# A change to a kernel

A Trainium2 kernel in raw Bass. Each change is traced through the code before it is run; then its result is given, and at the end why.

## The inputs

From the reference program:

~~~python
D_MODEL = 1024
BATCH = 1
SEQ = 512
DEPTH = 2
N_MIXERS = 2
N_META = 16
EXPAND = 2
E_POOL = EXPAND * D_MODEL
POOL_WINDOWS = (2, 4, 8, 16)
N_POOL_GROUPS = len(POOL_WINDOWS)
POOL_GROUP_DIM = E_POOL // N_POOL_GROUPS
E_HGRN = EXPAND * D_MODEL
HGRN_HEAD_DIM = 128
N_HGRN_HEADS = E_HGRN // HGRN_HEAD_DIM
CHUNK = 64
PAD_FRONT = (-N_META) % CHUNK
N_POOL_LAYERS = (DEPTH + 1) // 2
N_HGRN_LAYERS = DEPTH // 2
EPS = 1e-6
DEPTH_2 = 1
MLA_HEADS = 8
MLA_Q_RANK = 384
MLA_KV_RANK = 256
MLA_NOPE_DIM = 64
MLA_ROPE_DIM = 32
MLA_V_DIM = 64
MLA_QK_DIM = MLA_NOPE_DIM + MLA_ROPE_DIM
FOX_HEADS = 8
FOX_HEAD_DIM = 64
FOX_WIDTH = FOX_HEADS * FOX_HEAD_DIM
MIX_WIDTH = MLA_HEADS * MLA_V_DIM + FOX_WIDTH
ROPE_THETA = 10000.0
BLOCK_Q = 128
IN_SPLITS = (MLA_Q_RANK, MLA_KV_RANK, MLA_ROPE_DIM, FOX_WIDTH, FOX_WIDTH, FOX_WIDTH, FOX_HEADS)
IN_WIDTH = sum(IN_SPLITS)
PEER_HEADS = 8
N_KEYS = 128
N_EXPERTS = N_KEYS * N_KEYS
PEER_QDIM = 256
PEER_HALF = PEER_QDIM // 2
def setup_inputs(seed=0):
    out = dict(first_inputs(seed))
    for name, value in second_inputs(seed + 1).items():
        if name != "x":
            out[name + "_2"] = value
    return out
def setup_inputs(seed=0):
    import zlib
    import numpy as np
    out = dict(_drawn_inputs(seed))
    spreads = {}
    factors = {'b_ada_2': 5.865,
     'norm1_g_2': 8.0,
     'mla_qa_g_2': 8.0,
     'mla_kva_g_2': 8.0,
     'mla_q_g_2': 8.0,
     'mla_k_g_2': 8.0,
     'fox_q_g_2': 8.0,
     'fox_k_g_2': 8.0,
     'norm2_g_2': 6.728}
    for name, (base, spread) in spreads.items():
        noise = np.random.default_rng([zlib.crc32(name.encode()), seed]).standard_normal(out[name].shape)
        drawn = base * np.exp(spread * noise) if base else spread * noise
        out[name] = __import__('jax').numpy.asarray(drawn.astype(out[name].dtype))
    for name, factor in factors.items():
        out[name] = (out[name] * factor).astype(out[name].dtype)
    return out
~~~

## The kernel

This version passes the check below. Parts that the changes do not touch are left out, as marked.

~~~python
from contextlib import ExitStack
import numpy as np
import concourse.bass as bass
from concourse import mybir
ALU = mybir.AluOpType
ACT = mybir.ActivationFunctionType
F32 = mybir.dt.float32
F32R = mybir.dt.float32r
BF16 = mybir.dt.bfloat16
I32 = mybir.dt.int32
U32 = mybir.dt.uint32
AX_X = mybir.AxisListType.X
ds = bass.ds
P = 128
D = 1024
KC = D // P
SEQ = 512
META = 16
T = META + SEQ
HALF = T // 2
TT = SEQ // P
# ... lines 22 to 27 left out
HEADS = 16
LEVELS = (1, 2, 4, 8, 16, 32, 64)
CHUNKS = [(0, META)] + [(META + P * j, P) for j in range(TT)]
AH = 8
Q_RANK, KV_RANK, NOPE, ROPE, VD = 384, 256, 64, 32, 64
QK = NOPE + ROPE
# ... lines 34 to 43 left out
TOPK = 16
GRP = 2
GT = 64
ROWS = [("norm_w", 16), ("pool_scale", 16), ("hgrn_o_norm", 16), ("hgrn_lb_logits", 32), ("final_norm_w", 8),
        ("norm1_g_2", 8), ("norm2_g_2", 8), ("mla_qa_g_2", 3), ("mla_kva_g_2", 2), ("c_2", 8)]
COL, _n = {}, 0
for _name, _rows in ROWS:
    COL[_name] = _n
# ... lines 52 to 54 left out
class Chain:
    def __init__(self, eng, sem):
        self.eng, self.sem, self.n, self.base = eng, sem, 0, 0
    def link(self, ins):
        ins.then_inc(self.sem, 1)
        self.n += 1
        self.eng.wait_ge(self.sem, self.base + self.n)
    def enter(self, turn, per_turn):
        self.before, self.per_turn = self.base + self.n, per_turn
        self.base, self.n = turn * per_turn + self.before, 0
    def leave(self, turns):
        assert self.n == self.per_turn, (self.sem, self.n)
# ... lines 67 to 72 left out
class Phase:
    def __init__(self, nc, name):
        self.nc, self.name, self.ctx = nc, name, ExitStack()
# ... lines 76 to 80 left out
    def sb(self, name, shape, dt=F32):
        return self.ctx.enter_context(self.nc.sbuf_tensor(f"{self.name}_{name}", shape, dt))
    def ps(self, name, shape, dt=F32):
        return self.ctx.enter_context(self.nc.psum_tensor(f"{self.name}_{name}", shape, dt))
    def sem(self, name):
        sem = self.nc.alloc_semaphore(name=f"{self.name}_{name}")
        used_semaphores.append(sem)
        return sem
# ... lines 89 to 91 left out
class Norm:
    def __init__(self, keep, ph, x, out, gain, tokens, total, sums, rs, shift=None, parts=None,
                 spans=None):
        self.keep, self.x, self.out, self.gain, self.tokens, self.total = keep, x, out, gain, tokens, total
        self.sums, self.shift, self.parts, self.spans = sums, shift, parts, spans or [(0, tokens)]
        self.rs, self.warm = rs, ph.sb("n_warm", [P, 1])
        self.summed, self.rooted, self.own, self.scaled, self.ready, self.low = (
            ph.sem(s) for s in ("n_summed", "n_rooted", "n_own", "n_scaled", "n_ready", "n_low"))
    def pe(self, pe):
        half = self.tokens // 2
        for h in range(2):
            last = pe.matmul(self.sums[:, h, 0:half], self.keep["ones"][:, :], self.total[:, h * half:(h + 1) * half],
                             start=True, stop=True)
        last.then_inc(self.summed, 1)
    def act(self, act):
        act.activation(self.warm[:, :], self.keep["eps"][:, 0:1], ACT.Sqrt)
        act.wait_ge(self.summed, 1)
        act.activation(self.rs[:, :].rearrange("p (h t) -> p h t", h=2), self.sums[:, :, 0:self.tokens // 2], ACT.Sqrt,
                       bias=self.keep["eps"][:, 0:1], scale=1.0 / D).then_inc(self.rooted, 1)
        self.shifts(act, 0)
    def shifts(self, act, span):
        a, b = self.spans[span]
        for c in range(KC):
            act.wait_ge(self.scaled, span * KC + c + 1)
            if self.shift is not None:
                act.activation(self.out[:, c, a:b], self.out[:, c, a:b], ACT.Identity, bias=self.shift(c))\
                   .then_inc(self.ready, 1)
            else:
                act.activation(self.parts[0][:, c], self.out[:, c, :], ACT.Copy).then_inc(self.ready, 1)
    def dve(self, dve, span):
        a, b = self.spans[span]
        dve.wait_ge(self.rooted, 1)
        dve.reciprocal(self.rs[:, a:b], self.rs[:, a:b]).then_inc(self.own, 1)
        dve.wait_ge(self.own, span + 1)
        for c in range(KC):
            dve.scalar_tensor_tensor(out=self.out[:, c, a:b], in0=self.x[:, c, a:b], scalar=self.gain(c),
                                     in1=self.rs[:, a:b], op0=ALU.mult, op1=ALU.mult).then_inc(self.scaled, 1)
    def pool(self, pool):
        if self.parts:
            for c in range(KC):
                pool.wait_ge(self.ready, c + 1)
# ... lines 133 to 187 stand in the diff
    turns = D // P
    nsp = len(spans)
    tokens = spans[-1][0] + spans[-1][1]
    ak = KC // 2
    by_dve = kc * 5 // 8
    nt = len(totals)
    with Phase(nc, name) as ph:
        once = begun and "rl" in begun
        w = [None if early else ph.sb("w0", [P, kc, P])[:, :, :], ph.sb("w1", [P, kc, P])[:, :, :]]
        done = begun["rows"] if begun else 0
        wh = [begun["wh"] if begun and not once else ph.sb("wh0", [P, kc, P], F32R)[:, :, :],
              ph.sb("wh1", [P, kc, P], F32R)[:, :, :]]
        wl = [begun["wl"] if begun and not once else ph.sb("wl0", [P, kc, P], F32R)[:, :, :],
              ph.sb("wl1", [P, kc, P], F32R)[:, :, :]]
        wh0, wl0 = (begun["wh"], begun["wl"]) if once else (wh[0], wl[0])
        rh = begun["rh"] if begun else ph.sb("rh", [P, kc, tokens], F32R)
        rl = begun["rl"] if once else ph.sb("rl", [P, kc, tokens], F32R)
        aw = ph.sb("aw", [P, 2, ak, ADA_COLS if ada else 1])
        acc = ph.sb("acc", [P, 2, ADA_COLS if ada else 1])
        sq = ph.sb("sq", [P, nt, tokens])
        ps = ph.ps("ps", [P, 2, nsp, 512])
        pa = ph.ps("pa", [P, 2, 512])
        w_in = [ph.sem("w_in0"), ph.sem("w_in1")]
        aw_in = [ph.sem("aw_in0"), ph.sem("aw_in1")]
        (summed, taken, wh_done, wl_done, rh_done, rl_done, rl_done2, aw_used, acc_done, a_summed, own, sq_done,
         sq_added) = (
            ph.sem(s) for s in "summed taken wh_done wl_done rh_done rl_done rl_done2 aw_used acc_done a_summed own "
                               "sq_done sq_added".split())
        if early:
            w[0], w_in[0] = early
        if once:
            w_in[0] = begun["loaded"]
        blk = ph.block()
        view = weight.rearrange("(k p) n -> p k n", p=P)
# ... lines 222 to 252 left out
        def _(pe):
            pe.sem_inc(summed, 2)
            def partitions(m, b):
                pe.wait_ge(acc_done, m + 1)
                for c in range(ADA_COLS // P):
                    last = pe.matmul(pa[:, b, c:c + 1], acc[:, b, c * P:(c + 1) * P], keep["ones"][:, 0:1],
                                     start=True, stop=True)
                last.then_inc(a_summed, 1)
            def products(b, k, j, x, y):
                for s, (at, n) in enumerate(spans):
# ... lines 263 to 265 left out
            def step(m, b, i, first):
                pe.wait_ge(taken, (m + 1) * nsp)
                if first:
                    pe.wait_ge(wh_done, 1)
                    for j, (x, y) in enumerate(((wh0, rh), (wl0, rh), (wh0, rl))):
# ... lines 271 to 282 left out
                else:
                    pe.wait_ge(wl_done, m + 3)
                    for k in range(kc):
                        for j, (x, y) in enumerate(((wh[b], rh), (wh[b], rl), (wl[b], rh))):
                            last = products(b, k, j, x, y)
                last.then_inc(summed, 1)
# ... lines 289 to 294 left out
        def _(act):
            def high(m, b, i):
                act.wait_ge(w_in[b], (i + 1) * 16)
                act.wait_ge(summed, m + 1)
                act.activation(wh[b], w[b], ACT.Copy).then_inc(wh_done, 1)
            def squares(m, b):
                for j, (gain, total) in enumerate(totals):
# ... lines 302 to 304 left out
                    act.activation(sq[:, j], target(m), ACT.Square, scale=gain(m) if gain else 1.0)\
# ... lines 306 to 339 left out
        def _(dve):
            ch = Chain(dve, own)
# ... lines 342 to 348 left out
            def add(m, b):
                dve.wait_ge(a_summed, m + 1)
                n = ADA_COLS // P
                to = keep["mod"][:, ds((m + ada[1] * turns) * n, n)]
                dve.tensor_tensor(to, pa[:, b, 0:n], to, ALU.add)
            def add_squares(m):
                for j, (gain, total) in enumerate(totals):
                    dve.wait_ge(sq_done, m * nt + (j + 1))
                    dve.wait_ge(sq_added, m * nt + (j + 1))
                    dve.tensor_tensor(total[:, :], total[:, :], sq[:, j], ALU.add).then_inc(sq_added, 1)
            def step(m, b, i, first):
# ... lines 360 to 373 left out
                dve.wait_ge(summed, m + 3)
# ... lines 375 to 380 left out
            for gain, total in totals:
                dve.memset(total[:, :], 0.0).then_inc(sq_added, 1)
# ... lines 383 to 396 left out
    at = g * 512 + m * P
# ... lines 398 to 401 left out
def pool_phase(nc, io, keep, raw, uh2, ul2, next_w):
# ... lines 403 to 407 left out
    with Phase(nc, "pool") as ph:
# ... lines 409 to 424 left out
        w_in = [ph.sem(f"w_in{b}") for b in range(STAGES)]
        (inv_in, x_in, rows_in, consts_in, cols_in) = (ph.sem(s) for s in "inv_in x_in rows_in consts_in cols_in".split())
        (turned, cols_done, x_taken, squared, sq_added, norm_summed, rooted, rs_done, shifted, exped, next_high,
         wh_done, wl_done, xh_done, xl_done, summed, v_taken, g_taken, g_ready, d_taken, pooled, uh_done, ul_done,
         uh2_done, ul2_done, own) = (
            ph.sem(s) for s in "turned cols_done x_taken squared sq_added norm_summed rooted rs_done shifted exped next_high "
# ... lines 431 to 433 left out
        both = lambda a: a.rearrange("p (h t) -> p h t", h=2)
        hT, cols, total, lb = keep["hT"], keep["cols"], keep["total"], keep["lb"]
# ... lines 436 to 449 left out
        def _(sp):
            for t in range(TT):
                sp.dma_start(x_rows(t), io["x"][0, t * P:(t + 1) * P, :]).then_inc(x_in, 16)
            for to, src in list(row_loads())[1:6]:
                sp.dma_start(to, src).then_inc(rows_in, 16)
# ... lines 455 to 457 left out
            sp.dma_start(inv[:, :, :], io["k_inv_count"].rearrange("(a g) t -> a g t", a=1)
                         .to_broadcast([P, NG, T])).then_inc(inv_in, 16)
# ... lines 460 to 479 left out
        def _(pe):
            ident = keep["ident"]
# ... lines 482 to 488 left out
            for c in range(KC):
                if c == 4:
                    pe.wait_ge(rows_in, 16 * (len(ROWS) + 2))
                    pe.transpose(ps[:, 1, 0, 0:NROWS], prows, ident[0:NROWS, 0:NROWS]).then_inc(turned, 1)
                    pe.transpose(ps[:, 0, 0, 0:48], brows, ident[0:48, 0:48]).then_inc(turned, 1)
# ... lines 494 to 503 left out
            for n, (g, part, m) in enumerate(units):
# ... lines 505 to 520 left out
                else:
# ... lines 522 to 526 left out
                    elif n == 3:
                        pe.wait_ge(rooted, 1)
# ... lines 529 to 531 left out
                last.then_inc(summed, 1)
# ... lines 533 to 540 left out
        def _(act):
            def high(n):
# ... lines 543 to 545 left out
                if n >= 2:
                    act.wait_ge(summed, n - 1)
# ... lines 548 to 551 left out
            for to, src in list(row_loads())[:1] + list(row_loads())[6:]:
                act.dma_start(to, src).then_inc(rows_in, 16)
# ... lines 554 to 557 left out
            for c in range(KC):
# ... lines 559 to 561 left out
                act.activation(xh[:, c], hT[:, c, :], ACT.Copy, scale=gain(c)).then_inc(xh_done, 1)
            high(1)
            for c in range(KC):
# ... lines 565 to 568 left out
                act.activation(sq[:, c % 2], hT[:, c, :], ACT.Square).then_inc(squared, 1)
            high(3)
            act.wait_ge(norm_summed, 1)
            act.activation(both(rs), ps[:, 3, :, 0:HALF], ACT.Sqrt, bias=keep["eps"][:, 0:1], scale=1.0 / D)\
               .then_inc(rooted, 1)
            for n, (g, part, m) in enumerate(units):
                act.wait_ge(summed, n + 1)
# ... lines 576 to 594 left out
        def _(pool):
            gains = keep["gains"]
            col = lambda a: a.rearrange("(p a) -> p a", a=1)
            for c, name, rows in ((G_Q, "mla_q_g_2", QK), (G_K, "mla_k_g_2", QK), (G_BF, "b_f_2", AH)):
                pool.dma_start(gains[0:rows, c:c + 1], col(io[name])).then_inc(cols_in, 16)
            for c, name in ((G_FQ, "fox_q_g_2"), (G_FK, "fox_k_g_2")):
                for r in (0, FD):
                    pool.dma_start(gains[r:r + FD, c:c + 1], col(io[name])).then_inc(cols_in, 16)
# ... lines 603 to 619 left out
        def _(dve):
            ch = Chain(dve, own)
            for c in range(KC):
                if c == 4:
                    dve.wait_ge(turned, 5)
                    dve.tensor_copy(cols[:, :], ps[:, 1, 0, 0:NROWS]).then_inc(cols_done, 1)
# ... lines 626 to 631 left out
                dve.tensor_copy(hT[:, c, META:T], ps[:, 2 + c % 4 // 2, c % 2, :]).then_inc(x_taken, 1)
# ... lines 633 to 652 left out
            dve.wait_ge(rooted, 1)
            dve.reciprocal(rs, rs).then_inc(rs_done, 1)
            dve.wait_ge(rs_done, 1)
            dve.wait_ge(inv_in, 16)
            for g, window in enumerate(WINDOWS):
                for m in range(GC):
                    v = vp[m % 2]
                    dve.wait_ge(summed, 12 * g + m + 1)
# ... lines 661 to 677 left out
                for m in range(GC):
                    n = 12 * g + 4 + m
                    dve.wait_ge(summed, n + 1)
# ... lines 681 to 683 left out
                for m in range(GC):
                    n = 12 * g + 8 + m
                    dve.wait_ge(summed, n + 1)
# ... lines 687 to 705 left out
def hgrn_phase(nc, io, keep, hx, whl, wo, wo_in, og, w, w_in, masks, masks_in, ahead):
# ... lines 707 to 710 left out
    F, Q, GATE, I = range(4)
    PARTS = {Q: 0, F: 1, I: 2, GATE: 3}
    with Phase(nc, "hgrn") as ph:
# ... lines 714 to 733 left out
        (wh_done, wl_done, projected, proj_taken, own, sig_done, f_done, ln_done, k_done, cum_done,
         diff_done, exp_done, kq_done, kdiff_done, eb_done, hats_done, turned, kt_done, sc0_done, sc0_taken,
         sc_done, sc_masked, sc_added, v_turned, vt_done, kv_done, states_done, o_done, sq_done, ss_done,
         root_done, head_done, passed, row_done) = (
            ph.sem(s) for s in (
# ... lines 739 to 742 left out
        norm = Norm(keep, ph, keep["hT"], og[:, HEADS - KC:HEADS, :],
# ... lines 744 to 747 left out
        both = lambda a: a.rearrange("p (h t) -> p h t", h=2)
# ... lines 749 to 791 left out
        def _(pool):
# ... lines 793 to 796 left out
            def levels(n, b, some):
                pool.wait_ge(k_done, n + 1)
                pool.wait_ge(proj_taken, n * 4 + (Q + 1))
                for l in some:
# ... lines 801 to 805 left out
                    e, to = blocks(e_[:, l % 3], d, at), blocks(kq[:, l], d, at)
# ... lines 807 to 824 left out
        def _(act):
# ... lines 826 to 830 left out
            def decays(n, b):
                for l, d in enumerate(LEVELS):
# ... lines 833 to 838 left out
                    act.activation(e[:, :, :d], x[:, :, :d], ACT.Exp, scale=-1.0).then_inc(exp_done, 1)
                act.activation(qh[:, b], b_[:, :], ACT.Exp)
                act.activation(ebe[:, b, :], b_[:, META + P - 1:META + 3 * P:P], ACT.Exp).then_inc(eb_done, 1)
                act.wait_ge(kdiff_done, n + 1)
                act.activation(kh[:, :], kh[:, :], ACT.Exp).then_inc(eb_done, 1)
            def past_o(n, o_):
# ... lines 845 to 850 left out
                act.activation(osq[:, META:], pS[:, 0, :], ACT.Square).then_inc(sq_done, 1)
            def root(n, rs):
                act.wait_ge(ss_done, n + 1)
                act.activation(rs[:, 0:META], pM[:, 0, META:2 * META], ACT.Sqrt, bias=keep["eps"][:, 0:1],
                               scale=1.0 / P)
                act.activation(rs[:, META:], pS[:, 1, :], ACT.Sqrt, bias=keep["eps"][:, 0:1],
                               scale=1.0 / P).then_inc(root_done, 1)
            def step(n, b, ahead):
# ... lines 859 to 861 left out
                if has(n, 0):
                    act.wait_ge(v_turned, n + 1)
                    act.activation(vt[:, 1:, :], pp[:, 1, 0, :].rearrange("p (j v) -> p j v", j=TT), ACT.Copy)
                    act.activation(vt[0:META, 0, :], pp[0:META, 1, 1, 0:P], ACT.Copy).then_inc(vt_done, 1)
# ... lines 866 to 907 left out
        def _(pe):
            def project(n, part, begin=0, end=KC):
# ... lines 910 to 917 left out
                for c in range(begin, end):
                    if isinstance(n, int) and n == 0 and part == F:
                        pe.wait_ge(norm.low, c + 1)
# ... lines 921 to 932 left out
            def squares(n):
                pe.wait_ge(sq_done, n + 1)
                pe.matmul(pM[:, 0, META:2 * META], keep["ones"][:, :], osq[:, 0:META], start=True, stop=True)
                pe.matmul(pS[:, 1, :], keep["ones"][:, :], osq[:, META:], start=True, stop=True).then_inc(ss_done, 1)
            def scores(n, b, l):
# ... lines 938 to 945 left out
                to = bank_of(n, l)
# ... lines 947 to 978 left out
            def mixed(n, b):
# ... lines 980 to 982 left out
                for j in range(TT):
                    t = slice(j * P, (j + 1) * P)
                    pe.matmul(pS[:, 0, t], vt[:, 1 + j, :], sm[:, t], start=True, stop=False)
                    last = pe.matmul(pS[:, 0, t], state[:, j, :], qh[:, b, META + j * P:META + (j + 1) * P],
# ... lines 987 to 1029 left out
            norm.pe(pe)
# ... lines 1031 to 1033 left out
        def _(dve):
            ch = Chain(dve, own)
            lb = keep["lb"]
            c0 = COL["hgrn_o_norm"]
# ... lines 1038 to 1044 left out
            def sums(n):
# ... lines 1046 to 1051 left out
            def difference(n, l):
# ... lines 1053 to 1057 left out
                n_b = (T - at) // (2 * d)
                dve.tensor_tensor(blocks(dif[:, l % 2], d, at), x, x[:, :, d - 1:d].to_broadcast([P, n_b, 2 * d]),
                                  ALU.subtract).then_inc(diff_done, 1)
            def to_end(n):
                if has(n, 1):
                    dve.wait_ge(turned, n)
                end = b_[:, META - 1:META]
                dve.tensor_tensor(kh[:, 0:META], end.to_broadcast([P, META]), b_[:, 0:META], ALU.subtract)
                x = b_[:, META:KT].rearrange("p (j t) -> p j t", t=P)
                dve.tensor_tensor(kh[:, META:].rearrange("p (j t) -> p j t", t=P),
                                  x[:, :, P - 1:P].to_broadcast([P, TT - 1, P]), x, ALU.subtract)\
# ... lines 1069 to 1074 left out
            def mask(n, l):
# ... lines 1076 to 1078 left out
                if l == 0:
                    dve.tensor_tensor(four(sm[:, :]), four(bank_of(n, 0)), masks[:, 0:1, :].to_broadcast([P, TT, P]),
                                      ALU.mult).then_inc(sc_masked, 1)
                    dve.wait_ge(sc_masked, n * NL + 1)
                else:
# ... lines 1084 to 1087 left out
                    dve.tensor_tensor(packed(prod[:, :]), packed(bank_of(n, l)[:, 0:SEQ // 2]),
                                      only.to_broadcast([P, TT, m, d]), ALU.mult).then_inc(sc_masked, 1)
                    dve.wait_ge(sc_masked, n * NL + (l + 1))
                    to = seconds(sm[:, :], d)
                    ch.link(dve.tensor_tensor(to, to, prod[:, :].rearrange("p (m x) -> p m x", x=d), ALU.add))
            def mask_short(n):
                dve.wait_ge(sc0_done, n + 1)
                ch.link(dve.tensor_tensor(s0m[:, :, :], pM[0:META, 1, 0:NL0 * META].rearrange("p (l t) -> p l t", l=NL0),
                                          masks[0:META, 0:NL0, 0:META], ALU.mult))
# ... lines 1097 to 1107 left out
            def scaled(n, o_=o_, rs=rs):
                dve.wait_ge(root_done, n + 1)
                ch.link(dve.reciprocal(rs[:, :], rs[:, :]))
                ch.link(dve.scalar_tensor_tensor(out=rs[:, :], in0=o_[:, :], scalar=keep["cols"][:, ds(n + c0, 1)],
# ... lines 1112 to 1114 left out
            def step(n, b, ahead):
# ... lines 1116 to 1122 left out
                if ahead >= 1:
                    sums(n + 1)
# ... lines 1125 to 1134 left out
                    if kind == "m" and has(n, 0):
                        mask(n, int(l))
                if has(n, 0):
                    dve.sem_inc(sc_added, 1)
                    states(n, b)
                if has(n, 1):
                    scaled(n - 1)
                if ahead >= 1:
                    hats(n + 1, 1 - b)
            dve.sem_inc(head_done, 1)
            norm.dve(dve, 0)
            def last_step(n, b):
                dve.wait_ge(o_done, n)
                mask(n, 0)
                mask(n, 1)
                mask_short(n)
                for l in range(2, NL):
                    mask(n, l)
                dve.sem_inc(sc_added, 1)
                states(n, b)
                scaled(n - 1)
            walk(dve, lambda n, b, ahead: step(n, b, ahead) if ahead else last_step(n, b), ch, 13)
            scaled(HEADS - 1, last_o, last_rs)
def latent_phase(nc, io, keep, hm, la, oT, w, wl, w_in, wl_in, weighted, ahead):
    n_lat = (Q_RANK + KV_RANK) // P
    with Phase(nc, "latent") as ph:
        z, ex, lf, fc = (ph.sb(s, [AH, SEQ]) for s in ("z", "ex", "lf", "fc"))
        ones_row = ph.sb("ones_row", [AH, SEQ])
        pos_i = ph.sb("pos_i", [QK, SEQ], I32)
        ang, turns, red = (ph.sb(s, [QK, SEQ]) for s in ("ang", "turns", "red"))
        inv_freq = ph.sb("inv_freq", [QK, 1])
# ... lines 1166 to 1172 stand in the diff
        @blk.sync
        def _(sp):
            ahead(sp)
            sp.dma_start(pos_i[:, :], io["positions_2"].to_broadcast([QK, SEQ])).then_inc(k_in, 16)
            sp.dma_start(inv_freq[:, :], io["k_inv_freq"]).then_inc(k_in, 16)
            sp.dma_start(la["rot"][:, :], io["k_rot"]).then_inc(k_in, 16)
            sp.dma_start(la["pair"][:, :], io["k_pair"]).then_inc(k_in, 16)
            sp.dma_start(la["causal"][:, :], io["k_causal"]).then_inc(k_in, 16)
            sp.dma_start(la["sel"][:, :], io["k_sel"]).then_inc(k_in, 16)
        @blk.tensor
        def _(pe):
            norm.pe(pe)
            for kind, m in tiles:
                rows = {"f": AH, "k": QK, "l": P}[kind]
                pe.wait_ge(wl_in if kind == "f" else w_in, 16)
                for k in range(KC):
                    if kind == "f":
                        pe.wait_ge(norm.ready, k + 1)
                    lhs = wl[:, k, :] if kind == "f" else \
                        w[:, k, FQ_AT - QK:FQ_AT] if kind == "k" else w[:, k, m * P:(m + 1) * P]
                    last = pe.matmul(pr[0:rows, m, :], lhs, hm[:, k, :], start=k == 0, stop=k == KC - 1)
                last.then_inc(summed, 1)
        @blk.scalar
        def _(act):
            norm.act(act)
            for i, (kind, m) in enumerate(tiles):
                if kind == "f":
                    continue
                act.wait_ge(summed, i + 1)
                if kind == "k":
                    act.activation(la["kpe"][NOPE:QK, :], pr[NOPE:QK, m, :], ACT.Copy)
# ... lines 1204 to 1207 left out
                act.activation(la["lat"][:, m, :], pr[:, m, :], ACT.Copy)
                act.activation(oT[:, m, :], pr[:, m, :], ACT.Square)
                if m == 4:
                    act.wait_ge(z_done, 2)
                    act.activation(ex[:, :], ex[:, :], ACT.Exp, scale=-1.0).then_inc(ex_done, 1)
                    act.wait_ge(ex_done, 1)
                    act.activation(ex[:, :], ex[:, :], ACT.Ln, bias=1.0).then_inc(ln_done, 1)
        @blk.vector
        def _(dve):
            ch = Chain(dve, own)
            L, F = la["left"], la["right"]
            norm.dve(dve)
# ... lines 1220 to 1226 left out
            ch.link(dve.tensor_scalar(gains[0:QK, G_Q:G_Q + 1], gains[0:QK, G_Q:G_Q + 1], float(QK) ** -0.5, None, ALU.mult))
            ch.link(dve.tensor_scalar(gains[:, G_FQ:G_FQ + 1], gains[:, G_FQ:G_FQ + 1], float(FD) ** -0.5, None, ALU.mult))
            dve.wait_ge(summed, 1)
            ch.link(dve.tensor_scalar(z[:, :], pr[0:AH, 6, :], gains[0:AH, G_BF:G_BF + 1], None, ALU.add))
# ... lines 1231 to 1249 left out
            norm.residual(dve)
# ... lines 1251 to 1257 left out
def attention_phase(nc, io, keep, la, hm, oT, wm, wkv, wf, wm_in, wf_in):
    with Phase(nc, "attn") as ph:
        U, N = 2 * TT, AH
        mla = [p % 2 == 1 for p in range(N)]
        raw, sq = ph.sb("raw", [P, 4, SEQ]), ph.sb("sq", [P, 4, SEQ])
        rs, rsq = ph.sb("rs", [P, 2, SEQ]), ph.sb("rsq", [P, 2, TT])
        fraw, fsq, frs = (ph.sb(s, [P, 2, SEQ]) for s in ("fraw", "fsq", "frs"))
        turn, cos = ph.sb("turn", [P, 2, QK]), ph.sb("cos", [P, 2, SEQ])
        qk, fq, fk = ph.sb("qk", [P, 4, SEQ]), ph.sb("fq", [P, 2, SEQ]), ph.sb("fk", [P, 2, SEQ])
        ident, causal = ph.sb("ident", [P, P], F32R), ph.sb("causal", [P, P], F32R)
        tmp = ph.sb("tmp", [P, SEQ])
        v = ph.sb("v", [P, 2, TT, P])
        pr_, pT = ph.sb("p", [P, 3, SEQ]), ph.sb("pT", [P, 2, SEQ])
        nm, sums = ph.sb("nm", [P, U]), ph.sb("sums", [P, U])
        pr = ph.ps("pr", [P, 3, 512])
# ... lines 1273 to 1275 left out
        (filled, a_taken, v_taken, squared, fsquared, fnrm_done, qk_done, own, s_done, nm_done, e_done, p_done,
         t_done, pt_done, o_taken, right_done, pv_done, kpe_done, cos_done, gain_done, lat_summed, lat_rooted, lat_done, consts_done) = (
            ph.sem(s) for s in ("filled a_taken v_taken squared fsquared fnrm_done qk_done own s_done nm_done e_done "
# ... lines 1279 to 1281 left out
        gains, cols = keep["gains"], keep["cols"]
# ... lines 1283 to 1285 left out
        M_SLOTS = [[("raw", 0), ("raw", 2)], [("raw", 1), ("raw", 3), ("rot", 0)], [("ones", r) for r in order],
                   [("v", 0)], [("rot", 2)], [], [("rot", 1)], [("rot", 3)]]
        M_DVE = [[], [("rot", 0)], [], [("norm", 0), ("norm", 1), ("norm", 2)], [("rot", 2)], [("norm", 3)], [("rot", 1)],
                 [("rot", 3)]]
        F_SLOTS = [[("raw", 0)], [("raw", 1)], [("ones", 0), ("ones", 1)], [("v", 0)], [("v", 1)], [("v", 2)], [("v", 3)], []]
# ... lines 1291 to 1294 left out
        place = {e: g for g, e in enumerate(seq)}
        by_act = {e: i for i, e in enumerate(e for e in seq if e[1] != "rot")}
        by_dve = {e: i for i, e in enumerate(e for e in seq if e[1] == "rot")}
# ... lines 1298 to 1301 left out
        def bank(e):
            return pr[:, place[e] % 3, :]
# ... lines 1304 to 1309 left out
        def _(sp):
            for p in range(2, N):
# ... lines 1312 to 1318 left out
                else:
                    sp.wait_ge(filled, place[p - 2, "v", 0] + 1)
                    view = io["w_in_2"].rearrange("(k p) n -> p k n", p=P)
                    for m, at in enumerate((FQ_AT, FK_AT, FV_AT)):
                        sp.dma_start(wf[:, m], view[:, :, at + i * P:at + (i + 1) * P]).then_inc(wf_in, 16)
        @blk.tensor
        def _(pe):
            def fill(e):
# ... lines 1327 to 1329 left out
                to = bank(e)
                if g >= 3 and (kind != "v" or r == 0):
                    pe.wait_ge(*taken(seq[g - 3]))
                if mla[p] and kind == "raw":
# ... lines 1334 to 1338 left out
                    for c in range(n_k):
                        lhs = wm[:, c, r * QK:(r + 1) * QK] if r < 2 else wkv[:, c, (r - 2) * P:(r - 2) * P + NOPE]
                        last = pe.matmul(to[0:m, :], lhs, la["lat"][:, c if r < 2 else 3 + c, :],
                                         start=c == 0, stop=c == n_k - 1)
                elif kind == "raw":
                    if r == 0:
                        pe.wait_ge(wf_in, (i + 1) * 48)
                    for c in range(KC):
                        last = pe.matmul(to, wf[:, r, c, :], hm[:, c, :], start=c == 0, stop=c == KC - 1)
# ... lines 1348 to 1435 left out
        def _(pool):
            for p in range(N):
                i = p // 2
                if not mla[p]:
                    for r in range(2):
                        pool.wait_ge(*taken((p, "raw", r)))
                        if i:
                            pool.wait_ge(filled, place[p - 2, "ones", r] + 1)
                        pool.tensor_tensor(fsq[:, r, :], fraw[:, r, :], fraw[:, r, :], ALU.mult).then_inc(fsquared, 1)
                    continue
                for r in order:
                    pool.wait_ge(*taken((p, "raw", r)))
                    if i:
                        pool.wait_ge(filled, place[p - 2, "ones", r] + 1)
# ... lines 1450 to 1455 left out
        def _(act):
            def take(e):
# ... lines 1458 to 1478 left out
                else:
                    ins = act.activation(rs[0:QK, r - 2, :], src[0:QK, :], ACT.Sqrt, bias=keep["eps"][0:QK, 0:1],
                                         scale=1.0 / QK)
# ... lines 1482 to 1486 left out
            def exps(g):
# ... lines 1488 to 1490 left out
                scale = rsq[:, u // TT, g % TT:g % TT + 1] if mla[g // U] else 1.0
# ... lines 1492 to 1494 left out
                act.activation(pr_[:, g % 3, 0:n], pS[:, g % 3, 0:n], ACT.Exp, bias=nm[:, u:u + 1], scale=scale,
                               accum_out=sums[:, u:u + 1]).then_inc(e_done, 1)
# ... lines 1497 to 1519 left out
            for i, g in enumerate((G_Q, G_K)):
                gain = gains[0:QK, g:g + 1]
                act.activation(turn[0:QK, i, :], la["rot"][:, :], ACT.Copy, scale=gain).then_inc(gain_done, 1)
                act.activation(cos[0:QK, i, :], la["cos"][:, :], ACT.Copy, scale=gain).then_inc(gain_done, 1)
# ... lines 1524 to 1527 left out
        def _(dve):
            ch = Chain(dve, own)
            def entries(p, slot):
                i = p // 2
                for kind, r in (M_DVE if mla[p] else F_DVE)[slot]:
# ... lines 1533 to 1537 left out
                    elif kind == "norm" and mla[p]:
                        dve.wait_ge(*taken((p, "ones", r)))
                        root = rsq[:, r, :] if r < 2 else rs[0:QK, r - 2, :]
                        ch.link(dve.reciprocal(root, root))
                    elif kind in ("low", "high"):
                        dve.wait_ge(*taken((p, "ones", r)))
# ... lines 1544 to 1560 left out
            def largest(g):
# ... lines 1562 to 1564 left out
                to = nm[:, u:u + 1]
# ... lines 1566 to 1571 left out
            def scaled(g):
# ... lines 1573 to 1589 left out
            dve.tensor_copy(ident[:, :], keep["ident"][:, :]).then_inc(consts_done, 1)
# ... lines 1591 to 1599 left out
def peer_phase(nc, io, keep, h2, out, w, w_in, load):
# ... lines 1601 to 1605 left out
    UNITS = TT * PH
    AHEAD = 2
    with Phase(nc, "peer") as ph:
# ... lines 1609 to 1617 left out
        at = ph.sb("at", [P, 2, TOPK], U32)
# ... lines 1619 to 1622 left out
        ex, total = ph.sb("ex", [P, UNITS, TOPK]), ph.sb("total", [P, UNITS])
# ... lines 1624 to 1631 left out
        py = ph.ps("py", [P, D])
# ... lines 1633 to 1635 left out
        uv_in = [ph.sem(f"uv_in{b}") for b in range(DEPTH)]
        (k_in, sk_in, projected, q_taken, scored, c_taken, searched, own, hit_in, hit_out, idx_done, top_done, ex_done,
         h_turned, dotted, gelu_done, w_done, diag_done, v_used, v_added, x_turned, x_taken, scaled, y_taken,
         stored0, stored1) = (
            ph.sem(s) for s in "k_in sk_in projected q_taken scored c_taken searched own hit_in hit_out idx_done top_done ex_done "
# ... lines 1641 to 1643 left out
        norm = Norm(keep, ph, keep["xT"], h2,
# ... lines 1645 to 1652 left out
        xT, mod, ident = keep["xT"], keep["mod"], keep["ident"]
# ... lines 1654 to 1697 left out
        def _(dve):
            low = -3.0e38
            noted = [0]
            def note(ins):
                ins.then_inc(own, 1)
                noted[0] += 1
            def need():
                dve.wait_ge(own, noted[0])
            def route(r, piece):
# ... lines 1707 to 1756 left out
                elif piece == 10:
                    need()
                    where = atf[:, :, :].rearrange("p j (a k) -> p j a k", a=1).to_broadcast([P, 2, TOPK, TOPK])
                    dve.tensor_tensor(hit[:, r % 2], where,
                                      place[:, :, :].rearrange("p (j a) k -> p j a k", j=1)
                                      .to_broadcast([P, 2, TOPK, TOPK]), ALU.is_equal).then_inc(hit_in, 1)
# ... lines 1763 to 1799 left out
            def add(n):
# ... lines 1801 to 1804 left out
                if n % (PH * TOPK) == SHARE - 1:
                    if n >= SHARE:
                        dve.wait_ge(scaled, 2 * (s // PH))
# ... lines 1808 to 1812 left out
            def store(t):
# ... lines 1814 to 1818 left out
                dve.tensor_tensor(rows[:, t % 2, :], py[:, :], running[:, :], ALU.add).then_inc(scaled, 1)
                dve.wait_ge(scaled, 2 * t + 1)
                dve.tensor_tensor(rows[:, t % 2, :], rows[:, t % 2, :], g2[:, :], ALU.mult).then_inc(scaled, 1)
                dve.wait_ge(scaled, 2 * t + 2)
# ... lines 1823 to 1855 left out
        def _(act):
# ... lines 1857 to 1869 left out
            def exps(r):
                act.wait_ge(top_done, r + 1)
                act.activation(ex[:, r, :], top[:, r % 2, :], ACT.Exp, bias=ntop[:, r % 2, :],
                               accum_out=total[:, r:r + 1]).then_inc(ex_done, 1)
# ... lines 1874 to 1919 left out
        def _(pe):
# ... lines 1921 to 1928 left out
            def project(n, j, span):
# ... lines 1930 to 1935 left out
                for half in range(2) if j is None else (j,):
                    to = pQ[:, half * P:(half + 1) * P] if j is None else pQ[:, a:b]
                    for c in range(KC):
                        if i == 0 and half == 0:
                            pe.wait_ge(norm.ready, c + 1)
                        if i == 2:
                            pe.wait_ge(norm.ready, KC + c + 1)
# ... lines 1943 to 2033 left out
def program(nc, io, out, debug=None, stop=99):
    with Phase(nc, "keep") as ph:
        keep = {
            "ident": ph.sb("ident", [P, P]), "ones": ph.sb("ones", [P, P]), "eps": ph.sb("eps", [P, 1]),
            "gains": ph.sb("gains", [P, 5]), "cols": ph.sb("cols", [P, NROWS]), "mod": ph.sb("mod", [P, 48]),
            "lb": ph.sb("lb", [P, 2, EC]), "silu_c": ph.sb("silu_c", [P, KC]), "xT": ph.sb("xT", [P, KC, SEQ]), "total": ph.sb("total", [P, T]),
        }
        nc_keep[0] = keep
        cols = keep["cols"]
        def col(name, at=0):
            return lambda c: cols[:, COL[name] + at + c:COL[name] + at + c + 1]
        def show(name, ap):
            if debug and name in debug:
                with Phase(nc, "show_" + name) as q:
                    shown = q.sem("shown")
# ... lines 2049 to 2053 left out
        xT, mod = keep["xT"], keep["mod"]
        with Phase(nc, "first") as ph0:
            hT = keep["hT"] = ph0.sb("hT", [P, KC, T])
# ... lines 2057 to 2060 left out
            total, weighted = keep["total"], ph0.sb("weighted", [P, T])
            def rows(m):
                return hT[:, ds(m, 1), :].rearrange("p a t -> p (a t)")
            with Phase(nc, "p1") as ph1:
# ... lines 2065 to 2069 left out
                begun = {"rows": EC, "rh": uh2, "rl": ul2, "wh": first_w[0], "wl": first_w[1],
                         "loaded": ph1.sem("w0_in"), "source": view[:, :, 0:P]}
# ... lines 2072 to 2078 left out
            with Phase(nc, "p2") as ph2:
                og = ph2.sb("og", [P, HEADS, T])
                wo, wo_in = ph2.sb("wo", [P, EC, P]), ph2.sem("wo_in")
                hx, whl = ph2.sb("hx", [P, 2 * KC, T], F32R), ph2.sb("whl", [P, 2, EC, P], F32R)
                with Phase(nc, "p2n") as ph2n:
                    w, masks = ph2n.sb("w", [P, 2, KC, P]), ph2n.sb("masks", [P, 1 + len(LEVELS), P])
                    w_in, masks_in = [ph2n.sem("w_in0"), ph2n.sem("w_in1")], ph2n.sem("masks_in")
# ... lines 2086 to 2103 left out
            with Phase(nc, "p3") as ph3:
                hm = ph3.sb("hm", [P, KC, SEQ])
# ... lines 2106 to 2110 left out
                wo2, wo2_in = ph3.sb("wo2", [P, KC, P]), ph3.sem("wo2_in")
                with Phase(nc, "p3a") as ph3a:
                    wm, wkv = ph3a.sb("wm", [P, 3, 2 * QK]), ph3a.sb("wkv", [P, 2, 4 * FD])
                    wf = ph3a.sb("wf", [P, 3, KC, P])
                    wm_in, wf_in = ph3a.sem("wm_in"), ph3a.sem("wf_in")
                    with Phase(nc, "p3l") as ph3l:
                        w, wl = ph3l.sb("w", [P, KC, FQ_AT]), ph3l.sb("wl", [P, KC, AH])
                        w_in, wl_in = ph3l.sem("w_in"), ph3l.sem("wl_in")
# ... lines 2119 to 2144 left out
        with Phase(nc, "p4") as ph4:
            h2 = ph4.sb("h2", [P, KC, SEQ])
            w = ph4.sb("w", [P, 2, KC, 2 * P])
            w_in = [ph4.sem("w_in0"), ph4.sem("w_in1")]
# ... lines 2149 to 2167 left out
~~~

## The check

Each version is built for the chip and then run in the instruction-level simulator with its race detector on. The run must end, and the outputs must be finite and agree with the reference within bounds. A version can fail by a data race, a semaphore race, a deadlock, NaN or inf, wrong values, a read of memory that it has not written, or a refusal by the build. The simulator fills memory that was never written with NaN and refuses most reads of bytes that still belong to an earlier tile.

## Change 1, to the kernel above

~~~diff
--- before.py
+++ after.py
@@ -133,55 +133,67 @@
                 pool.tensor_tensor(self.parts[1][:, c], self.out[:, c, :], self.parts[0][:, c].bitcast(F32), ALU.subtract)\
                     .then_inc(self.low, 1)
 class NormPair:
-    def __init__(self, keep, ph, h, x, out, total, weighted, sums):
-        self.keep, self.h, self.x, self.out, self.total, self.weighted, self.sums = keep, h, x, out, total, weighted, sums
-        self.ra, self.rb, self.rab = (ph.sb(s, [P, SEQ]) for s in ("n_ra", "n_rb", "n_rab"))
+    def __init__(self, keep, ph, h, x, out, total, weighted, sums, rab, ra):
+        self.keep, self.h, self.x, self.out, self.total, self.weighted = keep, h, x, out, total, weighted
+        self.sums, self.rab, self.ra = sums, rab, ra
+        self.roots = ph.sb("n_roots", [P, 3, TT])
         self.gains, self.warm = ph.sb("n_gains", [P, KC]), ph.sb("n_warm", [P, 1])
-        self.summed, self.rooted, self.own, self.scaled, self.ready = (
-            ph.sem(s) for s in ("n_summed", "n_rooted", "n_own", "n_scaled", "n_ready"))
+        self.summed, self.rooted, self.own, self.scaled, self.ready, self.spread_done = (
+            ph.sem(s) for s in ("n_summed", "n_rooted", "n_own", "n_scaled", "n_ready", "n_spread"))
         at = COL["final_norm_w"]
         self.weight = keep["cols"][:, at:at + KC]
     def pe(self, pe):
-        for j, t in enumerate((self.total, self.weighted)):
-            pe.matmul(self.sums[:, j, :], self.keep["ones"][:, :], t[:, META:T], start=True, stop=True)\
-              .then_inc(self.summed, 1)
+        for i, t in enumerate((self.total, self.weighted)):
+            for j in range(TT):
+                last = pe.matmul(self.sums[:, i, j:j + 1], t[:, META + j * P:META + (j + 1) * P],
+                                 self.keep["ones"][:, 0:1], start=True, stop=True)
+            last.then_inc(self.summed, 1)
+        for i, to in ((2, self.rab), (0, self.ra)):
+            pe.wait_ge(self.scaled, 2)
+            for j in range(TT):
+                last = pe.matmul(to[:, j * P:(j + 1) * P], self.roots[:, i, j:j + 1].to_broadcast([P, P]),
+                                 self.keep["ident"][:, :], start=True, stop=True)
+            last.then_inc(self.spread_done, 1)
     def act(self, act):
         keep = self.keep
         act.activation(self.warm[:, :], keep["eps"][:, 0:1], ACT.Sqrt)
         act.wait_ge(self.summed, 1)
-        act.activation(self.ra[:, :], self.sums[:, 0, :], ACT.Sqrt, bias=keep["eps"][:, 0:1], scale=1.0 / D)\
+        act.activation(self.roots[:, 0], self.sums[:, 0, 0:TT], ACT.Sqrt, bias=keep["eps"][:, 0:1], scale=1.0 / D)\
            .then_inc(self.rooted, 1)
         act.wait_ge(self.scaled, 1)
-        act.activation(self.rb[:, :], self.rb[:, :], ACT.Sqrt, bias=keep["eps"][:, 0:1], scale=1.0 / D)\
+        act.activation(self.roots[:, 1], self.roots[:, 1], ACT.Sqrt, bias=keep["eps"][:, 0:1], scale=1.0 / D)\
            .then_inc(self.rooted, 1)
         for c in range(KC):
-            act.wait_ge(self.scaled, c + 2)
+            act.wait_ge(self.scaled, c + 3)
             act.activation(self.out[:, c, :], self.out[:, c, :], ACT.Identity, bias=keep["mod"][:, c:c + 1])\
                .then_inc(self.ready, 1)
     def dve(self, dve):
-        keep = self.keep
+        keep, roots = self.keep, self.roots
         ch = Chain(dve, self.own)
+        at = COL["norm1_g_2"]
         for s, name in ((1, "norm1_g_2"), (4, "norm2_g_2")):
             g = keep["cols"][:, COL[name]:COL[name] + KC]
             ch.link(dve.scalar_tensor_tensor(out=g, in0=keep["mod"][:, s * KC:(s + 1) * KC], scalar=1.0, in1=g,
                                              op0=ALU.add, op1=ALU.mult))
-        at = COL["norm1_g_2"]
-        ch.link(dve.tensor_tensor(self.gains[:, :], self.weight, keep["cols"][:, at:at + KC], ALU.mult))
+            if s == 1:
+                ch.link(dve.tensor_tensor(self.gains[:, :], self.weight, keep["cols"][:, at:at + KC], ALU.mult))
         dve.wait_ge(self.rooted, 1)
-        ch.link(dve.reciprocal(self.ra[:, :], self.ra[:, :]))
+        ch.link(dve.reciprocal(roots[:, 0], roots[:, 0]))
         dve.wait_ge(self.summed, 2)
-        ch.link(dve.tensor_tensor(self.rb[:, :], self.ra[:, :], self.sums[:, 1, :], ALU.mult))
-        dve.tensor_tensor(self.rb[:, :], self.rb[:, :], self.ra[:, :], ALU.mult).then_inc(self.scaled, 1)
+        ch.link(dve.tensor_tensor(roots[:, 1], roots[:, 0], self.sums[:, 1, 0:TT], ALU.mult))
+        dve.tensor_tensor(roots[:, 1], roots[:, 1], roots[:, 0], ALU.mult).then_inc(self.scaled, 1)
         dve.wait_ge(self.rooted, 2)
-        ch.link(dve.reciprocal(self.rb[:, :], self.rb[:, :]))
-        ch.link(dve.tensor_tensor(self.rab[:, :], self.ra[:, :], self.rb[:, :], ALU.mult))
+        ch.link(dve.reciprocal(roots[:, 1], roots[:, 1]))
+        dve.tensor_tensor(roots[:, 2], roots[:, 0], roots[:, 1], ALU.mult).then_inc(self.scaled, 1)
+        dve.wait_ge(self.spread_done, 1)
         for c in range(KC):
             dve.scalar_tensor_tensor(out=self.out[:, c, :], in0=self.h[:, c, :], scalar=self.gains[:, c:c + 1],
-                                     in1=self.rab[:, :], op0=ALU.mult, op1=ALU.mult).then_inc(self.scaled, 1)
+                                     in1=self.rab, op0=ALU.mult, op1=ALU.mult).then_inc(self.scaled, 1)
     def residual(self, dve):
+        dve.wait_ge(self.spread_done, 2)
         for c in range(KC):
             dve.scalar_tensor_tensor(out=self.x[:, c, :], in0=self.h[:, c, :], scalar=self.weight[:, c:c + 1],
-                                     in1=self.ra[:, :], op0=ALU.mult, op1=ALU.mult)
+                                     in1=self.ra, op0=ALU.mult, op1=ALU.mult)
 ADA_COLS = 6 * D // 2 // KC
 def product_phase(nc, name, weight, kc, rhs, spans, finish, keep, ada=None, early=None, target=None, totals=(),
                   begun=None):
@@ -1166,7 +1178,8 @@
         pr = ph.ps("pr", [P, 8, 512])
         k_in, summed, own, z_done, ex_done, ln_done, red_done = (
             ph.sem(s) for s in "k_in summed own z_done ex_done ln_done red_done".split())
-        norm = NormPair(keep, ph, keep["hT"][:, :, META:T], keep["xT"], hm, keep["total"], weighted, pr[:, 6:8, :])
+        norm = NormPair(keep, ph, keep["hT"][:, :, META:T], keep["xT"], hm, keep["total"], weighted,
+                        pr[:, 1:3, :], pr[:, 0, :], pr[:, 7, :])
         blk = ph.block()
         gains = keep["gains"]
         tiles = [("f", 6), ("l", 3), ("l", 4), ("k", 5), ("l", 0), ("l", 1), ("l", 2)]
~~~

### Trace

1. The diff, hunk by hunk:
- `NormPair.__init__`: `ra`, `rb` and `rab`, each [P, SEQ] in SBUF, go. `roots` [P, 3, TT] comes, with semaphore `spread_done`. `rab` and `ra` become PSUM arguments.
- `pe`: token sums become columns 0..3 of `sums[:, i]`. Two groups of four matmuls spread `roots` into `rab` and `ra`.
- `act`: both Sqrt calls work on `roots[:, 0]` and `roots[:, 1]`. The shift wait becomes `c + 3`.
- `dve`: the gains product moves inside the `s == 1` trip, the arithmetic moves to `roots`, a second `scaled` increment comes before the loop, and a wait on `spread_done` is added.
- `residual`: waits for `spread_done` 2 and reads `ra` from PSUM.
- `latent_phase`: `sums` moves from banks 6-7 to banks 1-2; `rab` is bank 0 and `ra` is bank 7.

2. Arithmetic of the sums. For i=0, j=0 the stationary operand is `t[:, 16:144]` (K=128, M=128) and the moving one is `ones[:, 0:1]` (N=1). The output at partition m is the sum over k of t[k, 16+m], which is token m's total. At j=3 the slice is 400:528, and T=528, so the last trip ends exactly at the buffer's edge. Four columns hold 512 tokens with the token in the partition, shape [P, 4]. `roots[:, 0]` and `sums[:, 0, 0:TT]` are both [P, 4].

3. Do the four `start=True` matmuls into one bank destroy each other? The Trainium skill's PSUM page says `first_mm` clears bits over the bank × quadrants, not data, and that this is harmless where nothing accumulates across. Each column is a complete group in one matmul. Columns 0..2 keep their values while column 3 is written. Closed for banks 1 and 2, and the same reasoning holds for the 128-column pieces of banks 0 and 7.

4. Arithmetic of the spread. `self.roots[:, i, j:j + 1].to_broadcast([P, P])` gives lhsT[k, m] = roots[k, i, j] for every m; `keep["ident"]` is rhs. The output [m, n] is the sum over k of roots[k]·ident[k, n], which is roots[n], the same in every partition m. Written at columns j·128..j·128+127, this is token j·128+n. For j=3 the columns are 384..511, inside one 2 KiB bank. That is the layout the old [P, SEQ] `rab` had: per token along the free axis, replicated over partitions. `i=2` is the product ra·rb and `i=0` is ra, matching the names `rab` and `ra`.

5. Operand legality. The stationary operand comes from SBUF with dim 0 stepping partitions and a free step of 0; both operands are fp32. Step 0 is an element step in the free dimension, which the access pattern carries. The Trainium skill does not state a refusal for a zero step on TensorE's stationary operand; a small doubt about the builder remains. VectorE may take at most one tensor input from PSUM. `in0=self.h` is SBUF with `in1=self.rab` PSUM; the residual has the same form with `ra`; `roots[:, 0]` times `self.sums[:, 1, 0:TT]` also has one PSUM input. `self.gains[:, c:c+1]` is a pointer scalar in SBUF. All are allowed.

6. Semaphore `scaled`, by hand. DVE increments it to 1 after forming roots[:, 1], to 2 after forming roots[:, 2], then to 3..10 over the eight chunks. ACT waits for 1 before the second Sqrt, then `c + 3`: 3 for c=0, 6 for c=3, 10 for c=7. Chunk c's own increment brings the count to c+3, so every shift follows its own write. Only DVE increments it. PE's two waits of 2 cannot pass on roots[:, 1] alone.

7. Is roots[:, 0] final when PE reads it? `ch.link(dve.reciprocal(roots[:, 0], roots[:, 0]))` waits for completion before the next DVE instruction, well before `scaled` 2. roots[:, 1] is written by DVE, then rooted by ACT after `scaled` 1, and read again by DVE after `rooted` 2. Its reciprocal is linked, and the next product reads it. No later instruction writes `roots`. Same-engine dependences all have a wait.

8. Could a cycle form? PE: sums → waits `scaled` 2. DVE needs `rooted` 1 (from `summed` 1), `summed` 2, and `rooted` 2 (ACT after `scaled` 1). None needs anything later on PE. After `scaled` 2, PE issues both spreads without needing DVE's loop. DVE waits for `spread_done` 1, runs the loop, ACT raises `ready`, and PE's "f" tile takes `k + 1`. The residual's wait for 2 is met by PE before any tile. No cycle.

9. Bank reuse. Tile order writes banks 6, 3, 4, 5, 0, 1, 2.
- Bank 1: ACT reads it for the first Sqrt after `summed` 1 while PE fills bank 2, a different bank.
- Bank 2: DVE reads it after `summed` 2, at which point PE sits at `scaled` 2.
- Bank 0: DVE reads it from `spread_done` 1 on while PE writes bank 7; no collision.

10. Does tile ("l", 0) overwrite `rab` in bank 0 while DVE still reads it? The "f" tile comes first, and at k=7 it has `pe.wait_ge(norm.ready, 8)`. `ready` 8 follows ACT's wait for `scaled` 10, that is, completion of DVE's eighth read of `rab`. PE then moves on to later tiles. Bank 1's ACT read precedes `ready` in the same chain, and bank 2's DVE read precedes `scaled` 1. All three overwrites are ordered.

11. Bank 7. The residual reads it late, after DVE's z work on bank 6. The tile indices are 0..6, and the PE body is printed whole, so nothing rewrites bank 7 inside the phase. ACT's printed work there is on banks m ≤ 5. PE writing other banks beside this read does not collide. Closed by `tiles = [("f", 6), ("l", 3), ...]`.

12. Moved gains line. In trip s=1, g is norm1's columns, linked; then `gains` is formed from `at = COL["norm1_g_2"]`, set before the loop. Values equal the old ones; norm2 follows independently. `ident` lives in `keep` and is the operand of earlier transposes, so its bytes exist. SBUF use falls. Some DVE lines of the phase are left out; whether they name a removed buffer cannot be read, and the verdict does not lean on them.

13. Weighing. Values, counts and bank lifetimes all agree. The riskiest access is the reuse of bank 0 by tile ("l", 0) after `rab`; it is closed by `pe.wait_ge(norm.ready, k + 1)` in the first tile. The remaining doubt is the zero-step stationary operand at build. The forecast is that the version passes.

Verdict before the run: it passes the check (chance of passing: 88 in 100).

### Result

The version passed the check. It also gave the right result on a Trainium2 chip.

## Why change 1 passed

A near version failed with a data race:

~~~text
PsumBankConflict: PSUM bank conflict (core 0): Activation READ(latent_pr) and the earlier PE WRITE(latent_pr) both use PSUM bank 5, partitions 0-31, and nothing orders them: the earlier instruction is PE instruction #7606 and engine Activation is only synchronized with PE instructions through #7602.
Prior Instruction I-8561 :  PE Matmult out=[dt.float32@latent_pr_set+2567:[[4096, 128], [1, 1]]] in=[dt.float32@keep_ones_set:[[128, 128], [1, 1]], dt.float32@first_weighted_set+400:[[528, 128], [1, 128]]] start_tensor_calc=True stop_tensor_calc=True tile_size=(128, 128) tile_position=(0, 0)  update:S[latent_n_summed]++1
[cut]
~~~

From that version to this one:

~~~diff
--- before.py
+++ after.py
@@ -146,5 +146,5 @@
         for i, t in enumerate((self.total, self.weighted)):
             for j in range(TT):
-                last = pe.matmul(self.sums[:, i * TT + j:i * TT + j + 1], t[:, META + j * P:META + (j + 1) * P],
+                last = pe.matmul(self.sums[:, i, j:j + 1], t[:, META + j * P:META + (j + 1) * P],
                                  self.keep["ones"][:, 0:1], start=True, stop=True)
             last.then_inc(self.summed, 1)
@@ -159,5 +159,5 @@
         act.activation(self.warm[:, :], keep["eps"][:, 0:1], ACT.Sqrt)
         act.wait_ge(self.summed, 1)
-        act.activation(self.roots[:, 0], self.sums[:, 0:TT], ACT.Sqrt, bias=keep["eps"][:, 0:1], scale=1.0 / D)\
+        act.activation(self.roots[:, 0], self.sums[:, 0, 0:TT], ACT.Sqrt, bias=keep["eps"][:, 0:1], scale=1.0 / D)\
            .then_inc(self.rooted, 1)
         act.wait_ge(self.scaled, 1)
@@ -181,5 +181,5 @@
         ch.link(dve.reciprocal(roots[:, 0], roots[:, 0]))
         dve.wait_ge(self.summed, 2)
-        ch.link(dve.tensor_tensor(roots[:, 1], roots[:, 0], self.sums[:, TT:2 * TT], ALU.mult))
+        ch.link(dve.tensor_tensor(roots[:, 1], roots[:, 0], self.sums[:, 1, 0:TT], ALU.mult))
         dve.tensor_tensor(roots[:, 1], roots[:, 1], roots[:, 0], ALU.mult).then_inc(self.scaled, 1)
         dve.wait_ge(self.rooted, 2)
@@ -1180,5 +1180,5 @@
             ph.sem(s) for s in "k_in summed own z_done ex_done ln_done red_done".split())
         norm = NormPair(keep, ph, keep["hT"][:, :, META:T], keep["xT"], hm, keep["total"], weighted,
-                        pr[:, 5, :], pr[:, 0, :], pr[:, 7, :])
+                        pr[:, 1:3, :], pr[:, 0, :], pr[:, 7, :])
         blk = ph.block()
         gains = keep["gains"]
~~~

The place most easily broken is the gap after the first `summed` increment. PE raises it after the four `total` matmuls and goes straight on to the four `weighted` ones, while `act.wait_ge(self.summed, 1)` releases ACT to read `self.sums[:, 0, 0:TT]`. Nothing orders that read against the second group. What keeps it right is the index `self.sums[:, i, j:j + 1]` with the argument `pr[:, 1:3, :]`: ACT reads bank 1 while PE writes bank 2.

The near version passed `pr[:, 5, :]` and wrote `self.sums[:, i * TT + j:i * TT + j + 1]`, so both groups shared bank 5 at columns 0..3 and 4..7. The message's output offset 2567 is 5·512 + 7: the last `weighted` matmul, whose input offset 400 is 16 + 3·128. ACT was synchronized only through #7602, four instructions before #7606. The reader is likely the first Sqrt, since the message prints no Activation instruction. Disjoint columns did not help: the Trainium skill's PSUM page says two engines collide by bank × quadrant, not by address, and the message applies that rule.

DVE's read of bank 2 waits for `summed` 2, after which PE stands at `scaled` 2. Bank 0 is rewritten only after `pe.wait_ge(norm.ready, k + 1)` has reached 8.

The trace in hindsight. Step 9 decided it: it placed ACT's read in bank 1 and PE's concurrent fill in bank 2, "a different bank", which is exactly what the near version lacked. Step 13 ranked the reuse of bank 0 by tile ("l", 0) as riskiest; the near run points instead to step 9's pair, though step 10's closure of bank 0 holds. The result settles step 5's doubt: the build took the zero-step stationary operand, and the chip run gave the right result with it. Steps 11 and 12 touched left-out lines: step 11 relied on ACT's printed work, and step 12 said that some DVE lines were left out and could not be read. The pass shows that no unseen line broke the check.

To carry over. When row sums shrink to a few columns and two groups could be packed into one PSUM bank over the same partitions, check whether another engine is released to read the first group while TensorE still writes the second; if so, each group needs its own bank, or the read must wait for both, or TensorE must wait for the read before it writes the second.
